# A change to a kernel

A Trainium2 kernel in Tile. Each change is traced through the code before it is run; then its result is given, and at the end why.

## The inputs

From the reference program:

~~~python
D_MODEL = 2048
BATCH = 1
SEQ = 256
DEPTH = 1
CHUNK = 64
N_MIXERS = 2
N_RWKV = (DEPTH + N_MIXERS - 1) // N_MIXERS
N_MAMBA = DEPTH // N_MIXERS
RWKV_HEAD = 64
RWKV_HEADS = D_MODEL // RWKV_HEAD
LORA_DECAY = 96
LORA_ICLR = 96
LORA_VALUE = 64
LORA_GATE = 256
GN_EPS = 64e-5
SSM_INNER = 2 * D_MODEL
SSM_HEAD = 64
SSM_HEADS = SSM_INNER // SSM_HEAD
SSM_GROUPS = 8
SSM_HPG = SSM_HEADS // SSM_GROUPS
SSM_STATE = 128
SSM_CONV = 4
SSM_BC = SSM_GROUPS * SSM_STATE
SSM_CONV_DIM = SSM_INNER + 2 * SSM_BC
SSM_PROJ = SSM_INNER + SSM_CONV_DIM + SSM_HEADS
FFN_HIDDEN = 5504
FFN_CONV = 3
RMS_EPS = 1e-6
N_MOD = 6
ATTN_WIDTH = D_MODEL // 2
HEAD_DIM = 64
N_Q_HEADS = ATTN_WIDTH // HEAD_DIM
N_KV_HEADS = 2
GROUP = N_Q_HEADS // N_KV_HEADS
KV_WIDTH = N_KV_HEADS * HEAD_DIM
WINDOW = 128
BLOCK = 128
RNN_WIDTH = D_MODEL - ATTN_WIDTH
RNN_HEAD_DIM = 128
N_RNN_HEADS = RNN_WIDTH // RNN_HEAD_DIM
MIX_WIDTH = ATTN_WIDTH + RNN_WIDTH
D_FF = 4 * D_MODEL
EPS = 1e-6
def setup_inputs(seed=0):
    out = dict(first_inputs(seed))
    for name, value in second_inputs(seed + 1).items():
        if name != "x":
            out[name + "_2"] = value
    return out
def setup_inputs(seed=0):
    import zlib
    import numpy as np
    out = dict(_drawn_inputs(seed))
    spreads = {}
    factors = {'rwkv_w1': 3.418,
     'rwkv_w2': 3.391,
     'rwkv_a0': 2.79,
     'rwkv_ln_b': 8.0,
     'ffn_conv_b': 8.0,
     'rnn_lb_logits_2': 8.0,
     'rnn_norm_gain_2': 2.827,
     'attn_sinks_2': 2.728,
     'attn_out_gain_2': 3.177}
    for name, (base, spread) in spreads.items():
        noise = np.random.default_rng([zlib.crc32(name.encode()), seed]).standard_normal(out[name].shape)
        drawn = base * np.exp(spread * noise) if base else spread * noise
        out[name] = jnp.asarray(drawn.astype(out[name].dtype))
    for name, factor in factors.items():
        out[name] = (out[name] * factor).astype(out[name].dtype)
    return out
~~~

## The kernel

This version passes the check below. Parts that the changes do not touch are left out, as marked.

~~~python
from contextlib import ExitStack
import numpy as np
import concourse.bass as bass
import concourse.tile as tile
from concourse import mybir
from concourse._compat import with_exitstack
F32 = mybir.dt.float32
F32R = mybir.dt.float32r
BF16 = mybir.dt.bfloat16
U32 = mybir.dt.uint32
AF = mybir.ActivationFunctionType
ALU = mybir.AluOpType
# ... lines 13 to 15 left out
D = 2048
KD = D // 128
S = 256
# ... lines 19 to 22 left out
KAPPA = float(np.exp(-0.5))
LN2 = float(np.log(2.0))
R1 = 1040
HQ = 4 * R1
CQ = 2 * HQ
# ... lines 28 to 42 stand in the diff
                  ("lev16", 64), ("lev32", 64)]:
    CST[_name] = (_n, _w)
# ... lines 45 to 54 left out
def constants():
# ... lines 56 to 70 left out
    put("lev32", ((t // 32 == 1) & (s // 32 == 0)).astype(np.float32))
    b = np.zeros((128, NCST2), np.float32)
    q = p[:, None]
    nd = np.full((128, 3, 128), -3e38, np.float32)
    k = p[None, :]
    nd[:, 0] = np.where(q >= k, -(q - k), -3e38)
    nd[:, 1] = np.where(q + 128 - k < 128, -(q + 128 - k), -3e38)
# ... lines 78 to 80 left out
    for i in range(7):
        c = 1 << i
        o = CST2[f"hm{i}"][0]
# ... lines 84 to 91 stand in the diff
    def __init__(self, ctx, tc, A, phases):
        self.tc, self.nc, self.A = tc, tc.nc, A
# ... lines 94 to 96 left out
        self.cp = pool("const")
        self.wp = pool("w")
        self.rp = pool("rx")
# ... lines 100 to 106 stand in the diff
        self.phases = phases
    def c(self, name):
        o, w = CST[name]
# ... lines 110 to 116 stand in the diff
        self.witems = items
        self.wraw, self.wspl, self.wown = {}, {}, {}
# ... lines 119 to 126 left out
    def wbuf(self, n, dt):
        self.wb[n].append(self.wb[n].pop(0))
# ... lines 129 to 139 left out
    def wsplit(self):
# ... lines 141 to 146 left out
        if j in self.wown:
            hi, lo = self.wown[j]
        else:
            hi, lo = self.wbuf("spl", (F32R, F32R))
            self.nlive += 1
        self.nc.scalar.copy(out=hi[:, :n], in_=t[:, :n])
# ... lines 153 to 167 left out
    def wnext(self, hold=False):
        j = self.ncur
        for i in self.wheld[:]:
            if not i[1]:
                self.wrelease(i)
        while self.nspl <= j:
            self.wsplit()
        self.ncur += 1
        self.wheld.append((j, hold))
        if not hold:
            self.wahead()
        return self.wspl.pop(j)
# ... lines 180 to 211 left out
    def flush(self):
        while self.deferred:
            self.deferred.pop(0)()
    def scratch(self):
        return self.hp.tile([128, 4 * D], F32, tag="hl", bufs=2, name="scratch")
    def feat(self, out, xhl, pump=0, every=4):
        nc = self.nc
        for half in range(2):
            hi, lo = self.wnext()
            for k in range(8):
                kc = half * 8 + k
                w = slice(k * 128, k * 128 + 128)
                nc.tensor.matmul(out, lhsT=hi[:, w], rhs=xhl[:, 0, kc, :], start=(kc == 0), stop=False)
                nc.tensor.matmul(out, lhsT=hi[:, w], rhs=xhl[:, 1, kc, :], start=False, stop=False)
                nc.tensor.matmul(out, lhsT=lo[:, w], rhs=xhl[:, 0, kc, :], start=False, stop=(kc == KD - 1))
                if k == 3:
                    self.flush()
                if pump and kc % every == every - 1:
                    self.pump(pump)
    def hilo(self, hi, lo, src, dve_hi=False):
# ... lines 232 to 239 left out
    def rsqrt_(self, out, src, scale, bias, load=True):
# ... lines 241 to 254 left out
        nc.vector.tensor_scalar(out=dg, in0=self.c("ident"), scalar1=rs, scalar2=None, op0=ALU.mult)
# ... lines 256 to 321 left out
            nc.vector.tensor_scalar(out=dg[tb], in0=self.c("ident"), scalar1=r, scalar2=None, op0=ALU.mult)
# ... lines 323 to 376 left out
    def ada_group(self, acc, ps, share):
# ... lines 378 to 380 left out
        for i in range(8):
            t = self.aready.pop(0)
            for e in range(2):
# ... lines 384 to 393 left out
                else:
                    nc.vector.scalar_tensor_tensor(out=acc, in0=t[:, w], scalar=sk, in1=acc, op0=ALU.mult, op1=ALU.add)
            self.aload()
            yield
        for j in range(4):
            nc.tensor.matmul(ps[:, j:j + 1], lhsT=acc[:, j * 128:j * 128 + 128], rhs=self.c("ones")[:, 0:1],
# ... lines 400 to 412 stand in the diff
                nc.scalar.dma_start(out=sb, in_=self.A["rows"][4, h * 1024:h * 1024 + 1024].partition_broadcast(128))
                yield
                t = bufs[(n + nb - 1) % nb]
# ... lines 416 to 426 stand in the diff
        w = slice(part * 16, part * 16 + 16)
        nc.vector.tensor_tensor(out=out, in0=self.asum[:, 0, w], in1=self.asum[:, 1, w], op=ALU.add)
        nc.vector.tensor_tensor(out=out, in0=out, in1=self.v(b, 0, 16), op=ALU.add)
        nc.vector.tensor_tensor(out=out, in0=out, in1=self.v(t, 0, 16), op=ALU.add)
    def ada_cols(self):
        self.ada_sum(self.Bf[:], 1, "b_shf", "t_shf")
        self.ada_sum(self.Af[:], 2, "b_scf", "t_scf")
        self.nc.vector.scalar_tensor_tensor(out=self.Af[:], in0=self.Af[:], scalar=1.0, in1=self.v("nffn", 0, 16),
                                            op0=ALU.add, op1=ALU.mult)
    def ada_gate(self, part, b, t, G, col, bank):
# ... lines 437 to 439 left out
        for cb in range(4):
            w = slice(cb * 512, cb * 512 + 512)
            p = bank()
            for i in range(4):
                nc.tensor.matmul(p[:, i, :], lhsT=col[:, cb * 4 + i:cb * 4 + i + 1].broadcast_to([128, 128]),
                                 rhs=self.c("ident"), start=True, stop=True)
            nc.vector.tensor_tensor(out=G[:, w], in0=p[:].rearrange("p a b -> p (a b)"), in1=G[:, w], op=ALU.mult)
            yield
    def norm_row(self, G, row):
        self.nc.sync.dma_start(out=G, in_=self.A["rows"][row, :].partition_broadcast(128))
    def run(self):
# ... lines 451 to 457 stand in the diff
        self.b8 = self.sm[:, 18:19]
        nc.vector.memset(self.eps, EPS)
        nc.vector.memset(self.gneps, GN_EPS)
        nc.vector.memset(self.b8, 7 * LN2)
        items, limits = [], []
        feat = lambda w: [(w[:, 0:1024], 1024), (w[:, 1024:2048], 1024)]
        if "rwkv" in ph:
            for k in range(16):
                items += [(A["w_r"][k, :, 0:1024], 1024), (A["w_r"][k, :, 1024:1792], 768)]
            for i in range(2):
# ... lines 468 to 480 stand in the diff
        tokw = lambda w, n: ([tokp(w, k, p) for k in range(n - 3) for p in range(2)]
                             + [tokp(w, k, p) for p in range(2) for k in range(n - 3, n)])
        if "ffn" in ph:
            for i in range(NFF):
                items += feat(A["ffn_in"][i]) + feat(A["ffn_in"][i + NFF])
            items += tokw(A["ffn_out"], NFF)
            self.tail_f = len(items)
            limits.append(len(items))
# ... lines 489 to 513 left out
        self.aunits = [(h, ch) for ch0, n in ((0, 16), (16, 32)) for h in range(2) for ch in range(ch0, ch0 + n)]
# ... lines 515 to 520 left out
        if "rwkv" not in ph:
# ... lines 522 to 524 left out
            with tc.tile_pool(name="pre", bufs=1) as wk:
# ... lines 526 to 545 left out
        if "mix" in ph:
            with tc.tile_pool(name="mg", bufs=1) as self.mixg:
# ... lines 548 to 552 left out
    def rwkv(self):
        nc, A, tc = self.nc, self.A, self.tc
        with ExitStack() as top:
# ... lines 556 to 561 stand in the diff
                self.dx = hp.tile([128, KD, S], F32, name="dx")
                with tc.tile_pool(name="st", bufs=1) as self.wk:
                    xr, xg = self.start()
                with tc.tile_pool(name="m0", bufs=1) as self.wk:
                    self.mixes(xr, xg)
            with ExitStack() as st:
# ... lines 568 to 570 left out
                self.finish_stream("s1", "s2")
            with tc.tile_pool(name="ep", bufs=1) as wk:
# ... lines 573 to 591 left out
    def lo(self, hl, t):
        self.nc.vector.tensor_tensor(out=hl[:, 1], in0=t[:], in1=hl[:, 0].bitcast(F32), op=ALU.subtract)
    def start(self):
        nc, A, wk = self.nc, self.A, self.wk
# ... lines 596 to 602 left out
        nc.vector.tensor_tensor(out=bt[:, 0, :], in0=self.v("b_shm", 0, 16), in1=self.v("t_shm", 0, 16), op=ALU.add)
        nc.vector.scalar_tensor_tensor(out=bt[:, 1, :], in0=self.v("b_scm", 0, 16), scalar=1.0,
                                       in1=self.v("t_scm", 0, 16), op0=ALU.add, op1=ALU.add)
# ... lines 606 to 622 left out
        def products(g):
            for kc in (2 * g, 2 * g + 1):
                for o, n in ((0, 8), (8, 6)):
                    hi, lo = self.wnext()
# ... lines 627 to 637 left out
        def prep(g):
            ab = wk.tile([128, 2, 2], F32, tag="ab", bufs=2, name="ab")
            w = slice(2 * g, 2 * g + 2)
            nc.vector.tensor_tensor(out=ab, in0=cols[:, g], in1=bt[:, :, w], op=ALU.add)
            nc.vector.tensor_tensor(out=ab[:, 1, :], in0=ab[:, 1, :], in1=self.v("nmix", 2 * g, 2), op=ALU.mult)
# ... lines 643 to 651 left out
        def product():
            while todo:
                try:
                    next(todo[0])
                    return
                except StopIteration:
                    todo.pop(0)
# ... lines 659 to 673 left out
        self.lb = rb[6]
        return xr, xg
    def mixes(self, xr, xg):
# ... lines 677 to 691 left out
        xk = self.newx(self.hp, "hl", 2)
# ... lines 693 to 699 left out
        xv = self.newx(self.hp, "hl", 2)
# ... lines 701 to 703 left out
        self.xk, self.xv = xk, xv
    def scan_pools(self, st):
        tc, nc = self.tc, self.nc
        self.sp = st.enter_context(tc.tile_pool(name="sc", bufs=1))
        z = self.T([64, 8, 64], "Tm")
        nc.vector.memset(z[:], 0.0)
        self.img = {}
        for i in range(2):
            for n in "PT":
                t = self.img[n, i] = self.dr.tile([1, 8 * CQ], F32, name=f"img{n}{i}")
                for hd in range(2):
# ... lines 715 to 723 stand in the diff
                                    op0=ALU.mult)
    def rows(self, t, hd):
# ... lines 726 to 728 left out
    def T(self, shape, tag, bufs=1):
        return self.sp.tile(list(shape), F32, tag=tag, bufs=bufs, name=tag)
    def misc(self, shape, name="mi"):
        i = self.miscb[self.nmisc % len(self.miscb)]
        self.nmisc += 1
        return self.bank(i, shape, name)
    def step(self, name, slot=None):
        g = self.strm.get(name)
        if g is None:
            return False
        if slot is not None and self.due.get(name, 0) > slot:
            return True
        try:
            self.due[name] = next(g)
            return True
        except StopIteration:
            self.strm[name] = None
            self.due[name] = 0
            return False
    def finish_stream(self, *names):
        while any([self.step(n) for n in names]):
            pass
    def jit(self):
        nc = self.nc
# ... lines 753 to 759 stand in the diff
            nb += 1
# ... lines 761 to 805 stand in the diff
            pass
        self.wlate = False
        self.wo()
    def lowrank(self, p, hi, lo, o, cis):
        nc = self.nc
        for i in range(2):
            for m, ci in enumerate(cis):
                w = slice(o + (m * 2 + i) * 128, o + (m * 2 + i) * 128 + 128)
                h = self.hid[:, ci]
                e = m == len(cis) - 1
                nc.tensor.matmul(p[:, i, :], lhsT=hi[:, w], rhs=h[:, 0, :], start=(m == 0), stop=False)
                nc.tensor.matmul(p[:, i, :], lhsT=hi[:, w], rhs=h[:, 1, :], start=False, stop=False)
                nc.tensor.matmul(p[:, i, :], lhsT=lo[:, w], rhs=h[:, 0, :], start=False, stop=e)
    def gate(self, g, p):
        t = self.gr[g]["g"] = self.T([128, 2, S], "zg")
        self.nc.scalar.copy(out=t, in_=p[:])
    def feat_p(self, out, xhl, pump):
        nc = self.nc
        for half in range(2):
            hi, lo = self.wnext()
            for k in range(8):
                kc = half * 8 + k
                w = slice(k * 128, k * 128 + 128)
                nc.tensor.matmul(out, lhsT=hi[:, w], rhs=xhl[:, 0, kc, :], start=(kc == 0), stop=False)
                nc.tensor.matmul(out, lhsT=hi[:, w], rhs=xhl[:, 1, kc, :], start=False, stop=False)
                nc.tensor.matmul(out, lhsT=lo[:, w], rhs=xhl[:, 0, kc, :], start=False, stop=(kc == KD - 1))
# ... lines 832 to 857 stand in the diff
        nc.tensor.matmul(fl(p[:]), lhsT=self.c("bones"), rhs=fl(C[:]), start=True, stop=True)
        nc.vector.tensor_scalar(out=rn, in0=p[:], scalar1=1e-24, scalar2=None, op0=ALU.max)
# ... lines 860 to 866 stand in the diff
                                    scalar2=self.half[:, 2, 2 * g + i:2 * g + i + 1], op0=ALU.add, op1=ALU.mult)
# ... lines 868 to 886 stand in the diff
                                           scalar=self.v("r_k", 2 * g + i), in1=kb[:, i * 4:i * 4 + 4, 64:128],
                                           op0=ALU.mult, op1=ALU.mult)
        kb4 = kb[:].rearrange("p c (j t) -> p c j t", j=2)
# ... lines 890 to 896 stand in the diff
            for hd, L in ((0, LA), (1, LB)):
                hs = slice(hd * 64, hd * 64 + 64)
                os = slice(64 - hd * 64, 128 - hd * 64)
                cs = slice(i * 4, i * 4 + 4)
                p = self.misc((128, 4, 128))
                for c in range(4):
                    nc.tensor.matmul(p[:, c, :], lhsT=kb[hs, i * 4 + c, :], rhs=L[hs, i * 4 + c, :], start=True,
                                     stop=True)
                mb = lambda s, w: mk[s, w].unsqueeze(1).broadcast_to([64, 4, w.stop - w.start])
                nc.scalar.copy(out=Aa[hs, cs, :], in_=p[0:64, :, 0:64])
                nc.vector.tensor_tensor(out=Aq[hs, cs, :], in0=p[0:64, :, 64:128], in1=mb(slice(0, 64), slice(64, 128)),
                                        op=ALU.mult)
# ... lines 909 to 922 stand in the diff
        P = T([64, 16, 16], "PG")
        tmp = T([64, 256], "tG")
        nc.vector.memset(P[:], 0.0)
        nc.vector.memset(P[:].rearrange("p a b -> p (a b)")[:, 0:256:17], 1.0)
        for t in range(1, 16):
            tv = tmp[:, 0:t * t].rearrange("p (a b) -> p a b", a=t)
            nc.vector.tensor_tensor(out=tv, in0=P[:, 0:t, 0:t], in1=G[:, 0:t, t].unsqueeze(1).broadcast_to([64, t, t]),
                                    op=ALU.mult)
# ... lines 931 to 937 stand in the diff
        for n, src in both:
            nc.sync.dma_start(out=self.blocks(self.img[n, g % 2]), in_=src[:])
        yield next(at)
        while self.chain < g - 1:
            assert self.step("s2")
        for n, src in both:
            d = f[n] = T([128, 8, 64], n + "m")
# ... lines 945 to 961 stand in the diff
                nc.tensor.transpose(p[:, i, b, :], f["v"][:, i, b * 128:b * 128 + 128], self.c("ident"))
        VA = f["VA"] = T([128, 2, 4, 64], "VA")
        VB = f["VB"] = T([128, 2, 4, 64], "VB")
        nc.gpsimd.memset(VA[0:64, :, 0, :], 0.0)
        nc.gpsimd.memset(VB[64:128, :, 0, :], 0.0)
        for o in range(2):
            src = slice(o * 64, o * 64 + 64)
            nc.scalar.copy(out=VA[64:128, :, o::2, :], in_=p[src, :, :, 0:64])
            nc.scalar.copy(out=VB[0:64, :, o::2, :], in_=p[src, :, :, 64:128])
        yield next(at)
# ... lines 972 to 976 left out
    def s2(self, g):
        nc, f = self.nc, self.gr[g]
        at = iter(self.SLOT2 if g < 7 else self.SLOT4)
        Aa, P, Tt = f["Aa"], f["P"], f["T"]
# ... lines 981 to 996 left out
        Aq, ecl = f["Aq"], f["ecl"]
# ... lines 998 to 1002 left out
        for c in range(4):
            ch = self.bank(6, (128, 2, 256), "ch")
# ... lines 1005 to 1023 left out
            for i in range(2):
                for h, L, V, k in HD:
                    if c < 3:
                        nc.tensor.matmul(ch[h, i, 128:192], lhsT=k[:, i * 4 + c, :], rhs=V[:, i, c, :], start=(c == 0),
                                         stop=(c == 0 or i == 1))
            if c < 3:
                for h, L, V, k in HD:
                    e = ecl[h, :].rearrange("p (f c) -> p f c", f=2)[:, :, c:c + 1].broadcast_to([64, 2, 64])
                    nc.vector.tensor_tensor(out=V[h, :, c + 1, :], in0=ch[h, :, 128:192], in1=e, op=ALU.mult)
            for i in range(2):
                for h, L, V, k in HD:
                    nc.tensor.matmul(yT[h, i, c, :], lhsT=V[h, i, c, :], rhs=Aq[h, i * 4 + c, :], start=False,
                                     stop=(c == 3 and i == 1))
            if c < 3:
# ... lines 1038 to 1044 stand in the diff
        nc.tensor.matmul(fl(p[:]), lhsT=self.c("center"), rhs=fl(y[:]), start=True, stop=True)
        y2 = self.T([128, 2, S], "Y")
        nc.scalar.activation(out=y2, in_=p[:], func=AF.Square)
        nc.scalar.copy(out=y, in_=p[:])
        yield next(at)
        p = self.misc((128, 2, S))
        nc.tensor.matmul(fl(p[:]), lhsT=self.c("bones"), rhs=fl(y2[:]), start=True, stop=True)
        self.rsqrt_(y2, p[:], 1.0 / 64, self.gneps)
        yield next(at)
        nc.vector.tensor_tensor(out=y, in0=y, in1=y2, op=ALU.mult)
        for i in range(2):
            ft = 2 * g + i
            nc.vector.scalar_tensor_tensor(out=y[:, i, :], in0=y[:, i, :], scalar=self.v("ln_w", ft),
                                           in1=f["bv"][:, i, :], op0=ALU.mult, op1=ALU.add)
            nc.vector.scalar_tensor_tensor(out=self.r[:, ft, :], in0=y[:, i, :], scalar=self.v("ln_b", ft),
                                           in1=f["g"][:, i, :], op0=ALU.add, op1=ALU.mult)
        self.ydone = 2 * g + 1
        yield next(at)
    def wo(self):
        nc = self.nc
        self.miscb = [4, 7]
        yhl = self.yhl = self.hp.tile([128, 2, KD, S], F32R, tag="hl", bufs=2, name="yhl")
        sc = self.scratch()
# ... lines 1068 to 1070 left out
        self.side = [self.ada_sums(self.aunits, v[0], v[1:4])] if "ffn" in self.phases else []
        gate = self.ada_gate(0, "b_gm", "t_gm", self.G, self.Af[:], lambda: self.misc((128, 4, 128), "gr"))
        next(gate)
# ... lines 1074 to 1079 stand in the diff
                    acc[tb, 2 * p + i] = self.bank(tb * 2 + i, (128, 512), "wo")
            j = 0
            if p == 0:
                split(0)
            for kc in range(12):
                if p == 0 and kc < 11:
                    split(kc + 1)
                hi, lo = self.wnext()
                self.pump(1 + kc % 2)
                if p == 0 and kc % 2 and kc < 8:
                    next(gate, None)
                for tb in range(2):
                    for i in range(2):
                        self.tok_mm(acc, hi[:, i * 512:i * 512 + 512], lo[:, i * 512:i * 512 + 512],
                                    (yhl[:, 0, kc, :], yhl[:, 1, kc, :]), kc, (tb,), kc == 0, p == 0 and kc == 11, (2 * p + i,))
                        for n in ("s2", "s1"):
                            self.step(n, j * 4 // 3)
                        j += 1
            self.finish_stream("s1", "s2")
            if p == 0:
# ... lines 1100 to 1109 stand in the diff
    def wo_tail(self, wk):
        nc, A = self.nc, self.A
# ... lines 1112 to 1115 left out
        for kc in range(12, KD):
            self.pump()
            hi, lo = self.wnext()
            self.tok_mm(acc, hi, lo, (yhl[:, 0, kc, :], yhl[:, 1, kc, :]), kc, (0, 1), False, kc == KD - 1, (2, 3))
# ... lines 1120 to 1131 left out
        def mm(tb, cb):
            o = slice(cb * 512, cb * 512 + 512)
            for n in range(m):
                kc = KD - m + n
                hi, lo = w[n]
# ... lines 1137 to 1145 left out
    def tok_all(self, wk, nk, src, G, z, gain):
        acc = {(tb, cb): self.bank(tb * 4 + cb, (128, 512), "ta") for tb in range(2) for cb in range(4)}
        sp = {}
# ... lines 1149 to 1152 left out
        for kc in range(nk - m):
# ... lines 1154 to 1157 left out
            for p in range(2):
                hi, lo = self.wnext()
# ... lines 1160 to 1162 left out
        def mm(tb, cb):
            for n in range(m):
                hi, lo = w[cb // 2 * m + n]
# ... lines 1166 to 1181 left out
    def ffn(self):
        nc, tc = self.nc, self.tc
        hl = self.hl
        sc = self.scratch()
        with tc.tile_pool(name="ff", bufs=1) as gp:
            G = gp.tile([128, D], F32, name="Gf")
            g = gp.tile([128, NFF, S], F32, name="g")
            with tc.tile_pool(name="fw", bufs=1) as wk:
# ... lines 1190 to 1209 left out
                gate = {}
# ... lines 1211 to 1224 left out
            with tc.tile_pool(name="fe", bufs=1) as wk:
# ... lines 1226 to 1229 left out
    def mix(self):
        nc, tc, A = self.nc, self.tc, self.A
        hl = self.hl
        G = self.mixg.tile([128, D], F32, name="G2")
        with tc.tile_pool(name="mx", bufs=1) as wk:
# ... lines 1235 to 1240 left out
            lb = wk.tile([128, 40], F32, name="lb")
# ... lines 1242 to 1255 left out
            nc.vector.tensor_scalar(out=self.nsink[:], in0=self.v("sink", 0, 16), scalar1=-1.0, scalar2=None,
                                    op0=ALU.mult)
# ... lines 1258 to 1272 left out
        with tc.tile_pool(name="mt", bufs=1) as wk:
# ... lines 1274 to 1277 left out
            def mm(tb, cb):
                o = slice(cb % 2 * 512, cb % 2 * 512 + 512)
                for n in range(m):
                    kc = MIXK[n - m]
                    hi, lo = w[n]
# ... lines 1283 to 1290 left out
    def mix_out(self, acc, p, ks):
# ... lines 1292 to 1295 left out
        for n, kc in enumerate(ks):
# ... lines 1297 to 1300 left out
            hi, lo = self.wnext()
# ... lines 1302 to 1326 left out
        while any([self.mstep(n) for n in self.mq]):
            pass
    def M(self, shape, tag, bufs=1):
# ... lines 1330 to 1378 left out
            nc.tensor.transpose(p[:, b, :], self.va[:, b * 128:b * 128 + 128], self.c("ident"))
        self.vt = self.M([128, 2, 128], "vt")
        nc.scalar.copy(out=self.vt, in_=p[:])
# ... lines 1382 to 1409 left out
            nc.tensor.transpose(p[:, j, :], s[:, j, :], self.c("ident"))
        t = self.M([128, 3, 128], "pT", 2)
        nc.scalar.copy(out=t, in_=p[:])
# ... lines 1413 to 1433 left out
    def _hgrn(self, h, d):
# ... lines 1435 to 1444 left out
            nc.tensor.transpose(p[:, b, :], v[:, b * 128:b * 128 + 128], self.c("ident"))
        vt = self.M([128, 2, 128], "hvt", 2)
        nc.scalar.copy(out=vt, in_=p[:])
# ... lines 1448 to 1457 left out
        for lev in range(8):
            c = 1 << lev
            nb = S // (2 * c)
# ... lines 1461 to 1492 left out
        nc.scalar.copy(out=o, in_=pf)
# ... lines 1494 to 1499 left out
        nc.vector.scalar_tensor_tensor(out=o, in0=o, scalar=self.v("rng"), in1=d[3], op0=ALU.mult,
                                       op1=ALU.mult)
# ... lines 1502 to 1504 left out
    def mlp(self):
        nc, tc, A = self.nc, self.tc, self.A
        hl = self.hl
        sc = self.scratch()
        G = sc[:, 0:D]
        nc.gpsimd.dma_start(out=G, in_=A["rows"][3, :].partition_broadcast(128))
        with tc.tile_pool(name="up", bufs=1) as up:
            u = up.tile([128, NUP, S], F32, name="u")
            def ev(p, i):
                nc.scalar.activation(out=u[:, i, :], in_=p[:], func=AF.Relu)
                nc.vector.tensor_tensor(out=u[:, i, :], in0=u[:, i, :], in1=u[:, i, :], op=ALU.mult)
# ... lines 1516 to 1520 left out
            with tc.tile_pool(name="me", bufs=1) as wk:
                self.wtail(self.tail_u, self.hp.tile([128, 4, 2, 1024], F32R, tag="hl", bufs=2, name="we")[:, 0:3])
                self.tok_all(wk, NUP, lambda kc: u[:, kc, :], G, sc[:, D:2 * D], None)
def layout(I):
    f = lambda n: np.asarray(I[n], np.float32) if np.asarray(I[n]).dtype != np.float32 else np.asarray(I[n])
    col = lambda v: np.ascontiguousarray(np.asarray(v).reshape(-1, 128).T)
    def feat(w):
        k, n = w.shape
        return np.ascontiguousarray(w.reshape(k // 128, 128, n // 128, 128).transpose(2, 1, 0, 3).reshape(n // 128, 128, k))
# ... lines 1530 to 1536 left out
    ab, at = f("ada_b"), f("ada_table")[0]
# ... lines 1538 to 1552 left out
    vec = np.zeros((128, NVEC), np.float32)
    for n, (a, w) in VEC.items():
        vec[:, a:a + w] = vals[n]
    o["vec"] = vec
    o["conv"] = np.concatenate([col(f("ffn_conv_w")[0, i]) for i in range(3)] + [col(f("ffn_conv_b")[0])], 1)
    o["rows"] = np.stack([f("norm_mix_post")[0], f("norm_ffn_post")[0], f("mix_post_gain_2")[0],
# ... lines 1559 to 1561 left out
    o["adat"] = np.ascontiguousarray(f("ada_w")[:, 2 * D:].reshape(2, 1024, 64, 128).transpose(0, 2, 3, 1))
    o["w_r"] = np.concatenate([f("rwkv_w_rkv")[0, 0][:, :1536], padc(f("rwkv_w1")[0], 128),
                               padc(f("rwkv_a1")[0], 128)], 1).reshape(16, 128, 1792)
    o["w_rkv"] = np.stack([feat(f("rwkv_w_rkv")[0, i]) for i in range(3)])
# ... lines 1566 to 1574 stand in the diff
    o["w_in2"] = feat(f("w_in_2")[0])
    o["w_out2"] = f("w_out_2")[0]
    o["w_up"] = feat(f("w_up_2")[0])
# ... lines 1578 to 1580 left out
def rwkv_hgrn_kernel(ctx: ExitStack, tc: tile.TileContext, A, phases=("rwkv", "ffn", "mix", "mlp")):
    with tc.manual_schedule():
        Kern(ctx, tc, A, phases).run()
def kernel(**inputs):
# ... lines 1585 to 1588 left out
    A = {n[3:]: nc.dram_tensor(n, a.shape, mybir.dt.from_np(a.dtype), kind="ExternalInput").ap()
         for n, a in arrays.items()}
    A["out"] = nc.dram_tensor("out", (S, D), F32, kind="ExternalOutput").ap()
# ... lines 1592 to 1595 left out
~~~

## The check

Each version is built for the chip and then run in the instruction-level simulator with its race detector on. The run must end, and the outputs must be finite and agree with the reference within bounds. A version can fail by a data race, a semaphore race, a deadlock, NaN or inf, wrong values, a read of memory that it has not written, or a refusal by the build. The simulator fills memory that was never written with NaN and refuses most reads of bytes that still belong to an earlier tile. Tile gives a tile its slot at its first write; tiles of one tag take their slots in the order in which the code first writes them, while other ready work may be reordered; a deadlock over slots is found when the kernel is built.

## Change 1, to the kernel above

~~~diff
--- before.py
+++ after.py
@@ -28,15 +28,15 @@
 VEC = {}
 _n = 0
 for _name, _w in [
-    ("c", 16), ("b_shm", 16), ("b_scm", 16), ("b_shf", 16), ("b_scf", 16),
-    ("t_shm", 16), ("t_scm", 16), ("t_shf", 16), ("t_scf", 16), ("b_gm", 16), ("t_gm", 16), ("b_gf", 16), ("t_gf", 16),
-    ("nmix", 16), ("nffn", 16), ("mu", 96), ("w0", 16), ("a0", 16), ("k_k", 16), ("k_a", 16),
-    ("r_k", 16), ("ln_w", 16), ("ln_b", 16), ("mixpre", 16), ("mlppre", 16),
-    ("attng", 8), ("lb", 16), ("rng", 1), ("sink", 16),
+    ("c", 16), ("b_shf", 16), ("b_scf", 16), ("t_shf", 16), ("t_scf", 16), ("b_gm", 16), ("t_gm", 16), ("b_gf", 16),
+    ("t_gf", 16), ("nffn", 16), ("w0", 16), ("a0", 16), ("k_k", 16), ("k_a", 16), ("r_k", 16), ("ln_w", 16),
+    ("ln_b", 16), ("mixpre", 16), ("mlppre", 16), ("attng", 8), ("lb", 16), ("rng", 1), ("sink", 16),
+    ("b_shm", 16), ("b_scm", 16), ("t_shm", 16), ("t_scm", 16), ("nmix", 16), ("mu", 96),
 ]:
     VEC[_name] = (_n, _w)
     _n += _w
 NVEC = _n
+NV1 = VEC["b_shm"][0]
 CST = {}
 _n = 0
 for _name, _w in [("ident", 128), ("ones", 128), ("bones", 128), ("center", 128), ("maskq", 128),
@@ -84,8 +84,9 @@
         b[:, o:o + 128] = (s // (2 * c) == t // (2 * c)) & (t // c % 2 == 1) & (s // c % 2 == 0)
     return a, b
 class Kern:
-    SLOT1 = [4, 8, 12, 17, 25, 28, 30, 31, 32, 40, 45, 47, 48, 50, 52, 54, 56, 60, 60, 61, 62, 63]
-    SLOT2 = [8, 14, 16, 20, 24, 26, 28, 32, 36, 38, 40, 42, 44, 46, 48, 48, 54, 57, 62, 64]
+    SLOT0 = [37, 41, 46, 50, 54, 64]
+    SLOT1 = [2, 5, 8, 11, 14, 18, 21, 24, 28, 31, 34, 37, 40, 43, 46, 50, 56, 62]
+    SLOT2 = [6, 11, 16, 21, 25, 28, 31, 34, 37, 40, 43, 46, 49, 52, 55, 57, 59, 61, 63, 64]
     SLOT4 = [4, 8, 11, 14, 18, 20, 22, 24, 26, 28, 30, 32, 34, 36, 38, 40, 44, 47, 51, 64]
     ASLOT, HSLOT = 8, 10
     SLOT3 = [3, 10, 17, 24, 31, 38, 45, 52, 59]
@@ -100,7 +101,7 @@
         self.hp = pool("hl")
         self.dr = pool("dr", space=DRAM)
         self.cst = self.cp.tile([128, NCST], F32, name="cst")
-        self.vec = self.cp.tile([128, NVEC], F32, name="vec")
+        self.vec = self.cp.tile([128, NV1], F32, name="vec")
         self.sm = self.cp.tile([128, 20], F32, name="sm")
         self.side = []
         self.deferred = []
@@ -110,7 +111,8 @@
         return self.cst[:, o:o + w]
     def v(self, name, i=0, n=1):
         o, _ = VEC[name]
-        return self.vec[:, o + i:o + i + n]
+        t, o = (self.vec0, o - NV1) if o >= NV1 else (self.vec, o)
+        return t[:, o + i:o + i + n]
     def bank(self, i, shape=(128, 512), name="bk"):
         return self.ps.tile(list(shape), F32, tag=f"b{i}", name=f"{name}{i}")
     def wstart(self, items):
@@ -400,13 +402,14 @@
                              start=False, stop=(j == 3))
     def ada_sums(self, units, sb, bufs):
         nc = self.nc
-        nb = len(bufs)
-        def load(n):
-            if n < len(units):
-                h, ch = units[n]
-                nc.scalar.dma_start(out=bufs[n % nb], in_=self.A["adat"][h, ch])
-        for n in range(nb - 1):
-            load(n)
+        nb, nxt = len(bufs), 0
+        def load(end):
+            nonlocal nxt
+            while nxt < min(end, len(units)):
+                h, ch = units[nxt]
+                nc.scalar.dma_start(out=bufs[nxt % nb], in_=self.A["adat"][h, ch])
+                nxt += 1
+        load(nb - 1)
         half = None
         for n, (h, ch) in enumerate(units):
             if h != half:
@@ -416,11 +419,14 @@
                 nc.scalar.activation(out=t, in_=sb, func=AF.Tanh, scale=0.5)
                 nc.vector.scalar_tensor_tensor(out=sb, in0=t, scalar=1.0, in1=sb, op0=ALU.add, op1=ALU.mult)
                 half = h
+                load(n + nb)
                 yield
-            load(n + nb - 1)
+            load(n + nb)
             t = bufs[n % nb]
             nc.vector.scalar_tensor_tensor(out=t, in0=t, scalar=0.5, in1=sb, op0=ALU.mult, op1=ALU.mult,
                                            accum_out=self.asum[:, h, ch:ch + 1])
+            if nb == 1 and n + 1 < len(units) and units[n + 1][0] == h:
+                load(n + 2)
             yield
     def ada_sum(self, out, part, b, t):
         nc = self.nc
@@ -451,7 +457,7 @@
         nc, A, tc = self.nc, self.A, self.tc
         ph = self.phases
         nc.sync.dma_start(out=self.cst[:], in_=A["cst"])
-        nc.sync.dma_start(out=self.vec[:], in_=A["vec"])
+        nc.sync.dma_start(out=self.vec[:], in_=A["vec"][:, 0:NV1])
         self.s = self.sm[:, 0:16]
         self.eps = self.sm[:, 16:17]
         self.gneps = self.sm[:, 17:18]
@@ -468,13 +474,14 @@
                 items += feat(A["lora1"][i])
             for i in range(12, 16):
                 items += feat(A["w_rkv"][0, i])
+            lora = lambda g, a, b: [(A["lora2"][g, :, a:b], b - a)]
             for g in range(8):
-                for m in (1, 2):
-                    items += feat(A["w_rkv"][m, 2 * g]) + feat(A["w_rkv"][m, 2 * g + 1])
-                items.append((A["lora2"][g], 1024) if g else (A["lora2"][g, :, 0:512], 512))
+                pair = lambda m: feat(A["w_rkv"][m, 2 * g]) + feat(A["w_rkv"][m, 2 * g + 1])
+                items += pair(1) + lora(g, 0, 1024 if g > 1 else 512) + pair(2)
+            items += lora(8, 512, 1024)
             wo = [[(A["w_o"][k * 128:k * 128 + 128, p * 1024:p * 1024 + 1024], 1024) for k in range(16)]
                   for p in range(2)]
-            items += wo[0][:12] + [(A["lora2"][8, :, 512:1024], 512)] + wo[1][:12] + wo[1][12:] + wo[0][12:]
+            items += wo[0][:12] + lora(9, 512, 1024) + wo[1][:12] + wo[1][12:] + wo[0][12:]
             self.tail_o = len(items)
             limits.append(len(items))
         tokp = lambda w, k, p: (w[k * 128:k * 128 + 128, p * 1024:p * 1024 + 1024], 1024)
@@ -556,6 +563,8 @@
             hidp = top.enter_context(tc.tile_pool(name="hid", bufs=1))
             self.hid = hidp.tile([128, 4, 2, S], F32R, name="hid")
             with tc.tile_pool(name="hpool", bufs=1) as hp, tc.tile_pool(name="pss", bufs=1, space=PSUM) as self.ps:
+                self.vec0 = hp.tile([128, NVEC - NV1], F32, name="vec0")
+                nc.sync.dma_start(out=self.vec0[:], in_=A["vec"][:, NV1:])
                 hx = hp.tile([128, KD, S + 1], F32, name="hx")
                 self.h, self.hs = hx[:, :, 1:S + 1], hx[:, :, 0:S]
                 nc.vector.memset(hx[:, :, 0:1], 0.0)
@@ -715,9 +724,9 @@
                     nc.sync.dma_start(out=self.rows(t, hd), in_=z[:])
         self.Ep = self.T([128, 8, 65], "Ep")
         nc.vector.memset(self.Ep[:, :, 0:1], 1.0)
-        self.scanm = self.sp.tile([128, 512], BF16, name="scanm")
+        self.scanm = self.sp.tile([128, 256], BF16, name="scanm")
         nc.vector.memset(self.scanm[:], 1.0)
-        nc.vector.memset(self.scanm[:, 0:512:64], 0.0)
+        nc.vector.memset(self.scanm[:, 0:256:64], 0.0)
         self.half = self.T([128, 3, 16], "half")
         for i, n in enumerate(("w0", "a0", "k_a")):
             nc.vector.tensor_scalar(out=self.half[:, i, :], in0=self.v(n, 0, 16), scalar1=0.5, scalar2=None,
@@ -753,7 +762,7 @@
         self.miscb, self.nmisc = [3, 4, 7], 0
         self.strm, self.due = {}, {}
         self.gr = {}
-        self.chain = self.ydone = -1
+        self.chain = self.ydone = self.kdone = -1
         nb = 0
         def nextbank(name):
             nonlocal nb
@@ -761,45 +770,50 @@
             return self.bank((nb - 1) % 3, (128, 2, S), name)
         self.wlate = True
         n3 = 64
-        ab = self.sp.tile([128, 3, 1024], F32, name="ab")
-        s3 = self.ada_sums(self.aunits[:n3], ab[:, 0, :], [ab[:, 1, :], ab[:, 2, :]])
+        ab = self.sp.tile([128, 2, 1024], F32, name="ab")
+        s3 = self.ada_sums(self.aunits[:n3], ab[:, 0, :], [ab[:, 1, :]])
         self.aunits = self.aunits[n3:]
         for g in range(8):
             f = self.gr[g] = {}
             j = 0
             def pump():
                 nonlocal j
-                for n in ("s2", "s1"):
+                for n in ("s2", "s1", "s0"):
                     self.step(n, j)
                 if j in self.SLOT3:
                     next(s3, None)
                 j += 1
-            for n, x in (("k", self.xk), ("v", self.xv)):
+            def product(n, x):
                 p = nextbank("p" + n)
                 for i in range(2):
                     self.feat_p(p[:, i, :], x, pump)
-                def ev(n=n, p=p, f=f):
+                def ev():
                     t = f[n] = self.T([128, 2, S], n)
                     nc.scalar.copy(out=t, in_=p[:])
                 self.deferred.append(ev)
+            product("k", self.xk)
             hi, lo = self.wnext()
             for n, o, ci in (("w", 0, 0), ("a", 256, 1)):
                 p = nextbank("z" + n)
                 self.lowrank(p, hi, lo, o, (ci,))
                 self.flush()
-                def ev(p=p, n=n, f=f, q=ci, g=g):
+                def ev(p=p, n=n, q=ci):
                     t = f[n] = self.T([128, 2, S], "z" + n)
                     for i in range(2):
                         nc.scalar.activation(out=t[:, i, :], in_=p[:, i, :], func=AF.Tanh, scale=0.5,
                                              bias=self.half[:, q, 2 * g + i:2 * g + i + 1])
                 self.deferred.append(ev)
-            if g:
+            if g > 1:
                 p = nextbank("zg")
                 self.lowrank(p, hi, lo, 512, (2, 3))
-            self.finish_stream("s1", "s2")
+            self.flush()
+            if g > 1:
+                self.gate(g - 2, p)
+            self.strm["s0"] = self.s0(g)
+            product("v", self.xv)
+            self.finish_stream("s0", "s1", "s2")
             self.flush()
             if g:
-                self.gate(g - 1, p)
                 self.strm["s2"] = self.s2(g - 1)
             self.strm["s1"] = self.s1(g)
         for _ in s3:
@@ -832,26 +846,30 @@
                 if kc == 2:
                     self.flush()
                 pump()
-    def s1(self, g):
+    def s0(self, g):
         nc, f = self.nc, self.gr[g]
         T = self.T
-        at = iter(self.SLOT1)
+        at = iter(self.SLOT0)
         c8 = lambda t: t.rearrange("p f (c t) -> p (f c) t", c=4)
         fl = lambda t: t.rearrange("p f t -> p (f t)")
         bc = lambda v: v.unsqueeze(2).broadcast_to([128, 2, S])
         vec2 = lambda n: self.v(n, 2 * g, 2)
+        yield next(at)
+        while self.kdone < g - 1:
+            assert self.step("s1")
         Ep = self.Ep
         sw, ta = f["w"], f["a"]
         nc.vector.tensor_scalar(out=sw, in0=sw, scalar1=0.5, scalar2=0.5, op0=ALU.mult, op1=ALU.add)
         C = T([128, 2, S], "C")
-        nc.vector.tensor_tensor_scan(fl(C[:]), self.scanm[:], fl(sw[:]), 0.0, op0=ALU.mult, op1=ALU.add)
+        for i in range(2):
+            nc.vector.tensor_tensor_scan(C[:, i, :], self.scanm[:], sw[:, i, :], 0.0, op0=ALU.mult, op1=ALU.add)
         nc.scalar.activation(out=Ep[:, :, 1:65], in_=c8(C[:]), func=AF.Exp, scale=-KAPPA)
         Em = sw
         nc.scalar.activation(out=Em, in_=C, func=AF.Exp, scale=KAPPA)
         yield next(at)
-        kkr = T([128, 2, S], "kkr")
+        kkr = f["kkr"] = T([128, 2, S], "kkr")
         nc.vector.tensor_tensor(out=kkr, in0=f["k"], in1=bc(vec2("k_k")), op=ALU.mult)
-        rn = rk = C
+        rn = rk = f["rk"] = C
         nc.scalar.activation(out=C, in_=kkr, func=AF.Square)
         yield next(at)
         p = self.misc((128, 2, S))
@@ -860,7 +878,7 @@
         self.lnset()
         nc.scalar.activation(out=rn, in_=rn, func=AF.Ln, scale=65536.0)
         nc.scalar.activation(out=rn, in_=rn, func=AF.Exp, scale=-0.5, bias=self.b8)
-        kb = T([128, 8, 128], "kb")
+        kb = f["kb"] = T([128, 8, 128], "kb")
         for i in range(2):
             nc.vector.tensor_scalar(out=kb[:, i * 4:i * 4 + 4, 64:128],
                                     in0=ta[:, i, :].rearrange("p (c t) -> p c t", c=4), scalar1=-1.0,
@@ -868,19 +886,11 @@
         nc.vector.scalar_tensor_tensor(out=kb[:, :, 64:128], in0=kb[:, :, 64:128], scalar=1.0, in1=c8(f["k"][:]),
                                        op0=ALU.add, op1=ALU.mult)
         yield next(at)
-        LA = f["LA"] = T([128, 8, 128], "LA", 2)
-        LB = f["LB"] = T([128, 8, 128], "LB", 2)
-        r = self.r[:, 2 * g:2 * g + 2, :]
-        nc.vector.tensor_tensor(out=LA[:, :, 64:128], in0=c8(r), in1=Ep[:, :, 1:65], op=ALU.mult)
         nc.vector.tensor_tensor(out=kkr, in0=rn, in1=kkr, op=ALU.mult)
-        nc.vector.scalar_tensor_tensor(out=LA[:, :, 0:64], in0=c8(kkr[:]), scalar=-2.0, in1=Ep[:, :, 0:64],
-                                       op0=ALU.mult, op1=ALU.mult)
-        nc.scalar.copy(out=LB[64:128], in_=LA[64:128])
-        ecl = f["ecl"] = T([128, 8], "ecl", 2)
-        nc.scalar.copy(out=ecl, in_=Ep[:, :, 64])
-        yield next(at)
         nc.vector.scalar_tensor_tensor(out=kb[:, :, 0:64], in0=c8(ta[:]), scalar=1.0, in1=c8(kkr[:]), op0=ALU.add,
                                        op1=ALU.mult)
+        yield next(at)
+        r = self.r[:, 2 * g:2 * g + 2, :]
         for i in range(2):
             nc.vector.scalar_tensor_tensor(out=rk[:, i, :].rearrange("p (c t) -> p c t", c=4),
                                            in0=r[:, i, :].rearrange("p (c t) -> p c t", c=4),
@@ -890,7 +900,29 @@
         nc.vector.tensor_tensor(out=kb4, in0=kb4, in1=c8(Em[:]).unsqueeze(2).broadcast_to([128, 8, 2, 64]),
                                 op=ALU.mult)
         yield next(at)
-        Aa = f["Aa"] = T([128, 8, 64], "Aa")
+    def s1(self, g):
+        nc, f = self.nc, self.gr[g]
+        T = self.T
+        at = iter(self.SLOT1)
+        c8 = lambda t: t.rearrange("p f (c t) -> p (f c) t", c=4)
+        fl = lambda t: t.rearrange("p f t -> p (f t)")
+        Ep, kb, kkr = self.Ep, f["kb"], f["kkr"]
+        LA = f["LA"] = T([128, 8, 128], "LA", 2)
+        LB = f["LB"] = T([128, 8, 128], "LB", 2)
+        r = self.r[:, 2 * g:2 * g + 2, :]
+        nc.vector.tensor_tensor(out=LA[:, :, 64:128], in0=c8(r), in1=Ep[:, :, 1:65], op=ALU.mult)
+        nc.vector.scalar_tensor_tensor(out=LA[:, :, 0:64], in0=c8(kkr[:]), scalar=-2.0, in1=Ep[:, :, 0:64],
+                                       op0=ALU.mult, op1=ALU.mult)
+        nc.scalar.copy(out=LB[64:128], in_=LA[64:128])
+        ecl = f["ecl"] = T([128, 8], "ecl", 2)
+        nc.scalar.copy(out=ecl, in_=Ep[:, :, 64])
+        yield next(at)
+        p = self.misc((128, 2, S))
+        nc.tensor.matmul(fl(p[:]), lhsT=self.c("bones"), rhs=fl(f["rk"][:]), start=True, stop=True)
+        bv = f["bv"] = T([128, 2, S], "bv", 2)
+        nc.vector.tensor_tensor(out=bv, in0=p[:], in1=f["v"], op=ALU.mult)
+        yield next(at)
+        Aa = f["Aa"] = T([128, 8, 64], "Aa", 2)
         Aq = f["Aq"] = T([128, 8, 64], "Aq", 2)
         mk = self.c("maskq")
         for i in range(2):
@@ -909,14 +941,21 @@
                 nc.vector.tensor_tensor(out=L[os, cs, :], in0=p[64:128], in1=mb(slice(64, 128), slice(0, 128)),
                                         op=ALU.mult)
                 yield next(at)
-        p = self.misc((128, 2, S))
-        nc.tensor.matmul(fl(p[:]), lhsT=self.c("bones"), rhs=fl(rk[:]), start=True, stop=True)
-        bv = f["bv"] = T([128, 2, S], "bv", 2)
-        nc.vector.tensor_tensor(out=bv, in0=p[:], in1=f["v"], op=ALU.mult)
         au = self.dr.tile([1, 8 * CQ], F32, tag="au", bufs=2, name="au")
         for hd in range(2):
             nc.sync.dma_start(out=self.rows(au, hd), in_=Aa[hd * 64:hd * 64 + 64])
-        yield next(at)
+        kA = f["kA"] = T([128, 8, 64], "kA", 2)
+        kB = f["kB"] = T([128, 8, 64], "kB", 2)
+        for i in range(2):
+            cs = slice(i * 4, i * 4 + 4)
+            p = self.misc((128, 4, 128))
+            for c in range(4):
+                nc.tensor.transpose(p[:, c, :], kb[:, i * 4 + c, :], self.c("ident"))
+            nc.scalar.copy(out=kA[:, cs, :], in_=p[:, :, 0:64])
+            nc.scalar.copy(out=kB[0:64, cs, :], in_=p[64:128, :, 64:128])
+            nc.scalar.copy(out=kB[64:128, cs, :], in_=p[0:64, :, 64:128])
+            self.kdone = g - 1 + i
+            yield next(at)
         G = T([64, 16, 16], "G")
         nc.sync.dma_start(out=G[:], in_=self.blocks(au))
         yield next(at)
@@ -931,7 +970,7 @@
             nc.vector.tensor_reduce(out=P[:, 0:t, t], in_=tv, axis=AX.X, op=ALU.add)
             if t in (4, 7, 9, 11, 13):
                 yield next(at)
-        Tt = T([64, 16, 16], "TG")
+        Tt = T([64, 16, 16], "tG")
         nc.vector.tensor_copy(out=Tt, in_=P[:].rearrange("p a b -> p b a"))
         yield next(at)
         both = (("T", Tt), ("P", P))
@@ -945,17 +984,6 @@
             for hd in range(2):
                 nc.sync.dma_start(out=d[hd * 64:hd * 64 + 64], in_=self.rows(self.img[n, g % 2], hd))
         yield next(at)
-        kA = f["kA"] = T([128, 8, 64], "kA")
-        kB = f["kB"] = T([128, 8, 64], "kB")
-        for i in range(2):
-            cs = slice(i * 4, i * 4 + 4)
-            p = self.misc((128, 4, 128))
-            for c in range(4):
-                nc.tensor.transpose(p[:, c, :], kb[:, i * 4 + c, :], self.c("ident"))
-            nc.scalar.copy(out=kA[:, cs, :], in_=p[:, :, 0:64])
-            nc.scalar.copy(out=kB[0:64, cs, :], in_=p[64:128, :, 64:128])
-            nc.scalar.copy(out=kB[64:128, cs, :], in_=p[0:64, :, 64:128])
-            yield next(at)
         p = self.misc((128, 2, 2, 128))
         for i in range(2):
             for b in range(2):
@@ -1038,7 +1066,7 @@
                 yield next(at)
         fl = lambda t: t.rearrange("p f t -> p (f t)")
         self.chain = g
-        y = self.T([128, 2, S], "kkr")
+        y = self.r[:, 2 * g:2 * g + 2, :]
         nc.scalar.copy(out=y, in_=yT[:].rearrange("p f c t -> p f (c t)"))
         yield next(at)
         p = self.misc((128, 2, S))
@@ -1074,6 +1102,12 @@
         acc = self.acc = {}
         def split(kc):
             self.hilo(yhl[:, 0, kc, :], yhl[:, 1, kc, :], self.r[:, kc, :])
+        def gate_y(g):
+            hi, lo = self.wnext()
+            q = self.misc((128, 2, S))
+            self.lowrank(q, hi, lo, 0, (2, 3))
+            self.gate(g, q)
+        gate_y(6)
         for p in range(2):
             for tb in range(2):
                 for i in range(2):
@@ -1100,10 +1134,7 @@
                 for tb in range(2):
                     for i in range(2):
                         nc.scalar.copy(out=self.part[:, tb, i * 512:i * 512 + 512], in_=acc[tb, i][:])
-                hi, lo = self.wnext()
-                q = self.misc((128, 2, S))
-                self.lowrank(q, hi, lo, 0, (2, 3))
-                self.gate(7, q)
+                gate_y(7)
                 self.strm["s2"] = self.s2(7)
             for kc in (12, 13) if p == 0 else (14, 15):
                 split(kc)
@@ -1566,9 +1597,9 @@
     o["lora1"] = feat(f("rwkv_g1")[0])
     l2 = np.stack([padr(f("rwkv_w2")[0], 128), padr(f("rwkv_a2")[0], 128), f("rwkv_g2")[0, :128], f("rwkv_g2")[0, 128:]])
     l2 = l2.reshape(4, 128, 8, 256).transpose(2, 1, 0, 3).reshape(8, 128, 2, 512)
-    o["lora2"] = np.zeros((9, 128, 1024), np.float32)
+    o["lora2"] = np.zeros((10, 128, 1024), np.float32)
     o["lora2"][:8, :, :512] = l2[:, :, 0]
-    o["lora2"][1:, :, 512:] = l2[:, :, 1]
+    o["lora2"][2:, :, 512:] = l2[:, :, 1]
     o["w_o"] = f("rwkv_w_o")[0]
     o["ffn_in"] = feat(f("ffn_w_in")[0])
     o["ffn_out"] = f("ffn_w_out")[0]
~~~

### Trace

1. Hunks in order.
 - VEC reordered, `NV1` added; `vec` shrinks, `vec0` holds the last six names.
 - SLOT0 new, SLOT1/SLOT2 retimed.
 - `v()` picks between the two tiles.
 - `ada_sums`: load cursor `nxt`, `nb == 1` supported.
 - Weight items: lora moved between k and v, gate lora two groups late, `lora2` has 10 rows.
 - `scanm` halved; `ab` has two rows.
 - `jit`: streams s0, s1, s2; `kdone`; gate(g-2).
 - s1 split into s0 and s1; `Aa`, `kA`, `kB` get 2 bufs; `TG` becomes `tG`.
 - s2: `y` lives in `self.r`.
 - wo: `gate_y(6)`, `gate_y(7)`.

2. Vec. Widths before `b_shm`: 16×16=256 to `t_gf`, `nffn`... counted as one sum: the old total is 553; the moved names are 5×16+96=176, so NV1=377. `vec0` is [128,176] and its DMA reads `A["vec"][:, NV1:]`, also 176. The moved names in print are read in `start()` (`b_shm`, `t_shm`, `b_scm`, `t_scm`, `nmix`), inside the `hpool` block after the DMA. `mu` has no printed reader; `mixes` is inside the same block. Any direct `self.vec[...]` slice would be in left-out lines. The layout fills by `VEC` name, so host order follows.

3. Space in the scan pool. Freed: vec 704, `scanm` 512, `ab` 4096, `TG` 1024, total 6336. Added: `Aa` 2048, `kA` 2048, `kB` 2048, total 6144. Net is 192 bytes less. In the `hpool` phase, +704 and -704 cancel. No growth anywhere.

4. Yields. s0: after creation 1, after `Em` 2, after Square 3, after `kb` 4, after the `kkr` products 5, end 6; SLOT0 has 6. s1: `ecl` 1, `bv` 2, mask loops 6, `kA` loops 8, `G` 9, five in the t loop 14, `Tt` 15, image out 16, image in 17, `VA` 18; SLOT1 has 18. The old body counted the same way gives 22, matching its old table, so no yield is hidden there. SLOT2 keeps 20 entries and s2 keeps its yields.

5. ada_sums, nb=1. n=0: `load(0)` loads nothing; sb arrives; `t=bufs[0]` is Tanh scratch, then `load(1)` fetches unit 0. Product in place; `units[1][0] == h`, so `load(2)` fetches unit 1 after the product. n=15: unit 16 has h=1, so nothing is fetched; n=16 uses bufs[0] as scratch, then `load(17)` fetches unit 16. Unit 63: `n + 1 < len(units)` is false. nb=3: `load(2)` fills buffers 0 and 1, scratch is buffer 2, then `load(3)` fills it; n=1 fetches unit 3 into buffer 0, consumed at n=0. Yields are 64+3×2=70 against 72 SLOT3 calls.

6. Weight order. Per g: pair(1) 4 items, lora 1, pair(2) 4. Code: `product("k")` takes 4 by two `feat_p` of two halves, `wnext` 1, `product("v")` 4. g=0,1: lora width 512, no gate. g=2: 1024, and `lora2[2:, :, 512:]` puts gate group 0 in row 2, matching `self.gate(g - 2, p)`. g=7 takes gate 5. Row 8 feeds `gate_y(6)` before the p loop, row 9 `gate_y(7)` after twelve items of wo[0]. The tiles hold columns 512:1024, hence offset 0, reaching column 512. Match.

7. PSUM banks 0-2. g=2: suppose pk takes bank b; zw b+1, za b+2, zg b, pv b+1. pk is evacuated by the flush after the zw lowrank, zw by the flush after za, both before reuse. za is evacuated before the next pk at b+2; zg by `gate` at once. pv is evacuated by the flush after `finish_stream`, before any later tile of its bank. Closures: each `ev` runs before `f` or `g` is rebound. The misc tiles are each written and read inside one step.

8. Does s0(g+1) overwrite what s1(g) still reads? j reaches 64 per group; s0 starts at j=32, yields 37. s1(g) reads Ep and kkr at slot 0, rk and v at slot 2. kA is finished in the step due at 21, setting `kdone = g - 1 + 1 = g`. At slot 37 s0(g+1) tests `kdone < g`: false. New kkr is written at 41, kb at 46, after those reads in program order, so Tile can give the single slot. For g=0 the test is -1 < -1. f["v"] of the next group is written only after `finish_stream`, while the VA transposes read the old one at 56. f["a"], f["w"], f["k"] are flushed before s0 is created.

9. Does s2(g-1), beside s1(g), lose operands? `Aa`, `kA`, `kB`, `LA`, `LB`, `Aq`, `ecl`, `bv` have two bufs; the tile from g-2 has its last reader in s2(g-2), drained one iteration earlier. `Tm`, `Pm`, `VA`, `VB` have one: s1(g) gets there at slot 50, where `while self.chain < g - 1` steps s2 up to the chain end. s2 still has four yields left, so `assert self.step("s2")` holds. Left-out lines of s2 could allocate a tag whose lifetime moved; print does not show it.

10. Is f["g"] there? s2(g-1) reads it in its last step, slot 63 of iteration g+1; `gate(g-1)` runs between k and v of that iteration, near slot 32. The forced run stops at the chain. `zg` has one buf; the earlier gate's reader was drained an iteration before. s2(6) meets `gate_y(6)`, issued before the wo loop; gate 7 comes after `finish_stream`.

11. `y = self.r[:, 2g:2g+2, :]`. Old r rows are read by s0(g) and the first step of s1(g), both earlier than s2(g). The center matmul takes a [128,512] contiguous view; the closing operations are elementwise on the same addresses. `split` in wo touches rows 0-11 while s2(6) writes 12-13; 12, 13 split after the drain, and 14, 15 after s2(7). The dtype of `self.r` stands in left-out lines; it already takes and gives the same vector operands.

12. `tG`: `Tt` follows the last reduce that reads `tmp`; equal 1024 bytes. The next group's `tmp` waits for the image DMA through the tile release. The split scan: [128,256] each, zero at columns 0, 64, 128, 192, initial 0.0, the same values as the 512-wide scan.

13. Engines: new accesses are ScalarE copies out of PSUM, VectorE on SBUF with at most one PSUM input (`bv`), DMAs on SBUF and DRAM. As the Trainium skill's PSUM page states, VectorE may take only one PSUM tensor; `bv` has f["v"] in SBUF.

14. Weighing: no fault found. The riskiest new access is s0(g+1) rewriting `Ep`, `C` and `kb` while s1(g) lives; `while self.kdone < g - 1` together with the tile dependencies closes it. Residual doubt sits in left-out parts of s2 and in direct uses of `vec`. The forecast is a pass.

Verdict before the run: it passes the check (chance of passing: 80 in 100).

### Result

The version passed the check.

## Why change 1 passed

A near version deadlocked:

~~~text
DeadlockException: Deadlock detected!
Tile VA_3669 (needed by I-3671, InstMemset from kernel.py::989) is waiting for a slot of tag 'VA' (without tag= or offset=, a tile's tag is its name) of pool 'sc' (bufs=1); all of that tag's slots are held by VA_3016.
Tile raw2_3213 (needed by I-3214, InstDMACopy from kernel.py::138) is waiting for a slot of tag 'raw20' of pool 'w' (bufs=1); all of that tag's slots are held by raw2_3002.
Tile Aa_3085 (needed by I-3092, InstTensorCopy from kernel.py::934) is waiting for a slot of tag 'Aa' (without tag= or offset=, a tile's tag is its name) of pool 'sc' (bufs=1); all of that tag's slots are held by Aa_2649.
[cut]
~~~

From that version to this one (the hunks that bear on the fault; 8 others are left out):

~~~diff
--- before.py
+++ after.py
@@ -919,5 +923,5 @@
         nc.vector.tensor_tensor(out=bv, in0=p[:], in1=f["v"], op=ALU.mult)
         yield next(at)
-        Aa = f["Aa"] = T([128, 8, 64], "Aa")
+        Aa = f["Aa"] = T([128, 8, 64], "Aa", 2)
         Aq = f["Aq"] = T([128, 8, 64], "Aq", 2)
         mk = self.c("maskq")
~~~

The place nearest to breaking is `Aa`. `s1(g)` and `s2(g-1)` run side by side in the iteration after g, and `s2` takes `Aa` at its start with `Aa, P, Tt = f["Aa"], f["P"], f["T"]`.

The new SLOT1 begins 2, 5, so `s1(g)` first writes its `Aa` at slot 5. The new SLOT2 begins at 6, so by then `s2(g-1)` has run only its first segment. Any later reads of the old `Aa` in `s2`, whose lines are left out, are issued after the new write. The line `T([128, 8, 64], "Aa", 2)` gives that write another slot. The slot's previous holder, from g-2, was last read by `s2(g-2)`, which `finish_stream` drained one iteration earlier.

The near version had `T([128, 8, 64], "Aa")`, one slot. Its message says so: `Aa_3085`, needed by I-3092, waits while `Aa_2649` holds the slot. Likely the readers that would release it stand behind I-3092; those lines of `s2` are left out. The `VA_3669` and `raw2_3213` waits are likely consequences.

In the starting kernel one slot sufficed: `Aa` was written at slot 25, after `s2` segments at 0, 8, 14, 16, 20 and 24. The rule, from the message and the build's slot handling: under `tc.manual_schedule()`, a one-slot tag must have its old readers issued ahead of the new first write wherever those readers would otherwise stand behind it on its engine or depend on work that does.

On a chip. No chip run of this version is shown, and a pass in the simulator leaves that open.

The trace in hindsight. Step 9 decided it: it lists `Aa` among the two-slot tags and shows that the holder from g-2 is drained. It did not work out slot 5 against slot 6, and step 14 ranked `Ep`, `C` and `kb` as riskier than `Aa`.

Step 2 is false in three numbers. "16×16=256 to `t_gf`": in the new order nine names of width 16 end at `t_gf`, which is 144. "the old total is 553": the widths sum to 521. "NV1=377": 521 less 176 is 345. The moved 176 is right, so nothing that follows changes. Step 3 counts `vec` under the scan pool, but `self.cp` holds it: the scan pool alone grows by 512 bytes, and the two pools together lose 192.

The other counts hold on recount: 6336 and 6144 bytes, 18 and 22 yields, 70 against 72 pumps, `kdone` at slot 21.

Steps 9 and 11 left doubts on left-out lines of `s2` and on the dtype of `self.r`; the pass settles them for this check.

To carry over. When a change moves a producer stream earlier than the consumer stream of the previous group, compare the slot of each tile's new first write with the slots of the old tile's remaining reads, and check that a tag whose lifetimes now overlap has two bufs.
